# A change to a kernel

A Trainium2 kernel in raw Bass. Each change is traced through the code before it is run; then its result is given, and at the end why.

## The inputs

From the reference program:

~~~python
D_MODEL = 1024
BATCH = 1
SEQ = 128
DEPTH = 2
DEC_BATCH = 1
DEC_SEQ = 512
PAST_LEN = 128
GRID_W = 64
Q_BLOCK = 128
ROPE_BASE = 10000.0
NORM_EPS = 1e-6
HA = 4
DA = 64
HB = 4
NOPE = 64
ROPE_B = 32
VB = 128
Q_LORA = 192
KV_LORA = 128
HC = 8
NC = 64
W_LORA = 64
A_LORA = 64
G_LORA = 128
WKV_LN_EPS = 64e-5
WKV_DECAY_SCALE = 0.606531
HD = 8
PD = 64
G_SSM = 2
NS = 64
CHUNK = 128
D_INNER = HD * PD
CONV_CH = D_INNER + 2 * G_SSM * NS
F_FF = 2816
A_COLS = 3 * HA * 2 * DA
B_COLS = Q_LORA + KV_LORA + ROPE_B
C_COLS = 3 * HC * NC + 2 * W_LORA + 2 * A_LORA + G_LORA
D_COLS = D_INNER + CONV_CH + HD
MIX_WIDTH = HA * 2 * DA + HB * VB
kernel_name = 'hybrid_diffusion_trunk_step'
~~~

The reference program's inputs, by name, type and shape:

~~~text
x_prompt: float32 [1, 128, 1024]
x_sample: float32 [1, 512, 1024]
cache_l0_k: float32 [1, 4, 128, 128]
cache_l0_v: float32 [1, 4, 128, 128]
cache_l0_ckv: float32 [1, 128, 128]
cache_l0_kpe: float32 [1, 128, 32]
state_l1_wkv_fwd: float32 [1, 8, 64, 64]
state_l1_wkv_bwd: float32 [1, 8, 64, 64]
state_l1_ssm_fwd: float32 [1, 8, 64, 64]
state_l1_ssm_bwd: float32 [1, 8, 64, 64]
c: float32 [1, 1024]
c_ctx: float32 [1024]
ada_w_0: float32 [1024, 6144]
ada_b_0: float32 [6144]
norm1_0: float32 [1024]
norm2_0: float32 [1024]
ffn_up_0: float32 [1024, 5632]
ffn_conv_w_0: float32 [3, 5632]
ffn_conv_b_0: float32 [5632]
ffn_down_0: float32 [2816, 1024]
l0_w_in: float32 [1024, 1888]
l0_lambda_q1: float32 [64]
l0_lambda_k1: float32 [64]
l0_lambda_q2: float32 [64]
l0_lambda_k2: float32 [64]
l0_subln: float32 [128]
l0_q_norm: float32 [192]
l0_w_uq: float32 [192, 384]
l0_kv_norm: float32 [128]
l0_w_ukv: float32 [128, 768]
l0_w_out: float32 [1024, 1024]
ada_w_1: float32 [1024, 6144]
ada_b_1: float32 [6144]
norm1_1: float32 [1024]
norm2_1: float32 [1024]
ffn_up_1: float32 [1024, 5632]
ffn_conv_w_1: float32 [3, 5632]
ffn_conv_b_1: float32 [5632]
ffn_down_1: float32 [2816, 1024]
l1_w_in: float32 [1024, 3208]
l1_mu: float32 [1920]
l1_w0: float32 [2, 512]
l1_w2: float32 [2, 64, 512]
l1_a0: float32 [2, 512]
l1_a2: float32 [2, 64, 512]
l1_g2: float32 [128, 512]
l1_k_k: float32 [512]
l1_k_a: float32 [512]
l1_r_k: float32 [8, 64]
l1_ln_w: float32 [512]
l1_ln_b: float32 [512]
l1_conv_w: float32 [3, 768]
l1_conv_b: float32 [768]
l1_A_log: float32 [2, 8]
l1_dt_bias: float32 [2, 8]
l1_D: float32 [2, 8]
l1_gnorm: float32 [512]
l1_w_out: float32 [1024, 1024]
norm_f: float32 [1024]
~~~

## The kernel

This version passes the check below. Parts that the changes do not touch are left out, as marked.

~~~python
import math
from contextlib import ExitStack
import numpy as np
import concourse.bass as bass
from concourse import mybir
F32 = mybir.dt.float32
F32R = mybir.dt.float32r
ALU = mybir.AluOpType
ACT = mybir.ActivationFunctionType
AXX = mybir.AxisListType.X
P = 128
D = 1024
KT = D // P
# ... lines 14 to 55 left out
def build(nc, t_in, t_out):
# ... lines 57 to 59 left out
    with ctx:
# ... lines 61 to 151 left out
        def sg(name):
            if name not in S:
                S[name] = sem(name)
            return S[name]
# ... lines 156 to 186 left out
        def project_split(pe, pair, wh, wl, xh, xl, nk, before=None, p1=P, toks=HALF, cut=NT // 2):
# ... lines 188 to 324 left out
        out_parts = lambda l: WP * (2 * l + NF * l)
# ... lines 326 to 412 left out
        def out_w_hi(act, l, b, part):
# ... lines 414 to 416 left out
            w = SLOT // WP
# ... lines 418 to 421 left out
        def out_w_lo(dve, l, b, part):
# ... lines 423 to 425 left out
            w = SLOT // WP
            at = SLOT * (n % RING) + w * part
            dve.tensor_tensor(wl_b[:, at:at + w], ring[:, at:at + w],
                              wh_b[:, SLOT * b + w * part:SLOT * b + w * part + w].bitcast(F32), ALU.subtract)\
                .then_inc(sg("w_lo"), 1)
        def wout0_pe(pe):
# ... lines 432 to 437 left out
                w[b] = v(wh_b, SLOT * b), v(wl_b, SLOT * (n % RING))
            def operands(k):
                if k % 2 == 0:
                    pe.wait_ge(sg("w_lo"), k // 2 + 1)
                pe.wait_ge(sg("x_lo"), out_tiles(0) + k + 1)
            def unit(u, before=None):
                m, a, b = units[u]
                if u >= 2:
                    pe.wait_ge(sg("res_done"), RES0[s] + u - 1)
                wh, wl = w[m // 4]
                c = P * (m % 4)
                project_split(pe, u % 2, lambda k: wh[:, k, c:c + P], lambda k: wl[:, k, c:c + P], xl, xh, KT, before,
                              toks=HALF if b - a == NT else ((a, b),), cut=NT // 2 if b - a == NT else CUT)\
                    .then_inc(sg("res_prod"), 1)
            block(0)
            unit(0, operands)
            batch_turn(pe, 1)
            for u in range(1, 4):
                unit(u)
            released.append((sg("res_prod"), RES0[s] + 4))
            block(1)
            pe.wait_ge(sg("w_lo"), 2 * WP)
            for u in range(4, 8):
                unit(u)
            unit(8, lambda k: part_sum(pe, s, 0) if k == 4 else None)
            part_turn(pe, s, 0)
            for u in range(9, 12):
                unit(u)
            released.append((sg("res_prod"), RES0[s] + 12))
        def wout_pe(pe, s, begun):
            units = res_units(s)
            v = lambda buf, slot: buf[:, SLOT * slot:SLOT * slot + SLOT].rearrange("p (k c) -> p k c", k=KT)
            assert begun is not None
            w = {0: (ow2_b[:, :].rearrange("p (k c) -> p k c", k=KT), v(wl_b, wout_first[1] % RING))}
            def unit(u, before=None):
                m, a, b = units[u]
                pe.wait_ge(sg("res_done"), RES0[s] + u - 1)
                wh, wl = w[m // 4]
                c, c_hi = P * (m % 4), P * (m % 4) - (256 if m < 4 else 0)
                project_split(pe, u % 2, lambda k: wh[:, k, c_hi:c_hi + P], lambda k: wl[:, k, c:c + P], oh2, ol2, KT, before,
                              toks=HALF if b - a == NT else ((a, b),), cut=NT // 2 if b - a == NT else CUT)\
                    .then_inc(sg("res_prod"), 1)
            pe.wait_ge(sg("x_lo"), out_tiles(2) + KT)
            pe.wait_ge(sg("w_lo"), out_parts(1) + WP)
            for u in range(2, 4):
                unit(u)
            released.append((sg("res_prod"), RES0[s] + 4))
            next_block(pe)
            w[1] = v(wh_b, 1), v(wl_b, (wout_first[1] + 1) % RING)
            pe.wait_ge(sg("w_lo"), out_parts(1) + 2 * WP)
            for u in range(4, 8):
                unit(u)
            unit(8, lambda k: part_sum(pe, s, 0) if k == 4 else None)
            part_turn(pe, s, 0)
            for u in range(9, 12):
                unit(u)
            released.append((sg("res_prod"), RES0[s] + 12))
        def wout_act(act, s, shift):
            for u in range(8):
                res_square(act, s, u)
                if u < 2:
                    for part in (2 * u, 2 * u + 1):
                        out_w_hi(act, s // 2, 1, part)
                if u == 3:
                    for part in range(WP):
                        w_hi_act(act, s // 2, 0, part, WP)
            part_root(act, s, 0)
            for t in range(KT):
                part_hi(act, s, 0, t, shift)
                if t in (2, 4):
                    res_square(act, s, 6 + t // 2 + 1)
            res_square(act, s, 10)
            res_square(act, s, 11)
            part_root(act, s, 1)
            for t in range(KT):
                part_hi(act, s, 1, t, shift)
        def wout_dve(dve, s, gate, gain, shift, ch):
            for u in range(8):
                if u >= 4:
                    w_lo_dve(dve, s // 2, 0, u - 4, WP)
                if u >= 1:
                    res_add(dve, s, u - 1)
                residual_dve(dve, s, u, gate, early_psum if u >= 4 else spair if s == 0 or u >= 2 else pair_ap)
                if u < 2:
                    for part in (2 * u, 2 * u + 1):
                        out_w_lo(dve, s // 2, 1, part)
            part_spread(dve, s, 0, ch)
            residual_dve(dve, s, 8, gate, early_psum)
            def beside(t):
                if t in (2, 4):
                    u = 8 + t // 2
                    res_add(dve, s, u - 1)
                    residual_dve(dve, s, u, gate, early_psum)
            part_tiles(dve, s, 0, gain, shift, beside)
            res_add(dve, s, 10)
            residual_dve(dve, s, 11, gate, early_psum)
            part_spread(dve, s, 1, ch)
            part_tiles(dve, s, 1, gain, shift)
            dve.wait_ge(sg("res_done"), RES0[s + 1])
        tk = area(W0)
        G_b = tk(FT * NT)
        G = lambda t, a=0, b=NT: tile(G_b, t, a, b)
        cacc = tk(4 * NT)
        def conv3_dve(dve, acc, psrc, w0, w2, ch, final=None):
            for i, (a, b) in enumerate(SEG):
                ch(dve.scalar_tensor_tensor(acc(a + 1, b), psrc(a, b - 1), w0, acc(a + 1, b), ALU.mult, ALU.add))
            for i, (a, b) in enumerate(SEG):
                ins = dve.scalar_tensor_tensor(acc(a, b - 1), psrc(a + 1, b), w2, acc(a, b - 1), ALU.mult, ALU.add)
                if i == 1 and final is not None:
                    ins.then_inc(final, 1)
                else:
                    ch(ins)
        wh_b = rounded("w_hi", "work", W0 + (FT + 4) * NT, 2 * SLOT)
        assert W0 + (FT + 4) * NT + 2 * SLOT <= WN
        wl_b = rounded("w_lo", "ring", 0, RING * SLOT)
        oh2_b, ol2_b = rounded("o_hi", "work", W0, KT * NT), rounded("o_lo", "work", W0 + KT * NT, KT * NT)
        ow2_b = rounded("o_w_hi", "work", W0 + 2 * KT * NT, SLOT // 2)
        oh2 = lambda t, a=0, b=NT: tile(oh2_b, t, a, b)
        ol2 = lambda t, a=0, b=NT: tile(ol2_b, t, a, b)
        xh_b, xl_b = rounded("x_hi_r", "merged", 0, KT * NT), rounded("x_lo_r", "work", 0, KT * NT)
        xh = lambda t, a=0, b=NT: tile(xh_b, t, a, b)
        xl = lambda t, a=0, b=NT: tile(xl_b, t, a, b)
        gl_b = rounded("g_lo", "work", W0, FT * NT)
        gh_conv, gh_stat = rounded("g_hi_conv", "work", W0 + FT * NT, 4 * NT), rounded("g_hi_stat", "stat", 0, 2 * NT)
        gl = lambda t, a=0, b=NT: tile(gl_b, t, a, b)
        def gh(t, a=0, b=NT):
            for buf, n in ((gh_stat, 2), (xl_b, KT), (xh_b, KT), (gh_conv, 4)):
                if t < n:
                    return tile(buf, t, a, b)
                t -= n
        NF = FT // 2 + KT
        wout_first = [[n for n, b in enumerate(blocks) if b[0] == "wout"][2 * l] for l in range(2)]
        f_first = [[n for n, b in enumerate(blocks) if b[0] == "up"][FT // 2 * l] for l in range(2)]
        def w_hi_act(act, l, f, part, parts):
            n = f_first[l] + f
            if part == 0:
                act.wait_ge(full[n % RING], 16 * parts_before[n % RING][n + 1])
                if f >= 2:
                    act.wait_ge(*released[n - 2])
            w = (SLOT if f < FT // 2 else FT * P) // parts
            act.activation(wh_b[:, SLOT * (f % 2) + w * part:SLOT * (f % 2) + w * part + w],
                           ring[:, SLOT * (n % RING) + w * part:SLOT * (n % RING) + w * part + w], ACT.Copy)\
                .then_inc(sg("w_hi"), 1)
            w_parts["act"] += 1
        def w_lo_dve(dve, l, f, part, parts):
            n = f_first[l] + f
            w_parts["dve"] += 1
            dve.wait_ge(sg("w_hi"), w_parts["dve"])
            w = (SLOT if f < FT // 2 else FT * P) // parts
            at = SLOT * (n % RING) + w * part
            dve.tensor_tensor(wl_b[:, at:at + w], ring[:, at:at + w],
                              wh_b[:, SLOT * (f % 2) + w * part:SLOT * (f % 2) + w * part + w].bitcast(F32), ALU.subtract)\
                .then_inc(sg("w_lo"), 1)
        w_parts = {"act": 0, "dve": 0}
        WP = 4
        PARTS_AT = ((0,), (1, 2), (3,), ())
        def split_block(pe, l, f):
            n = f_first[l] + f
            w = next_block(pe)
            kt, width = blocks[n][1][0][1], blocks[n][1][0][4]
            pe.wait_ge(sg("w_lo"), out_parts(l) + WP * (2 + f + 1))
            v = lambda buf, slot: buf[:, SLOT * slot:SLOT * slot + kt * width].rearrange("p (k c) -> p k c", k=kt)
            return v(wh_b, f % 2), v(wl_b, n % RING)
        def ffn_pe(pe, l):
            s = 2 * l
            for b in range(FT // 2):
# ... lines 604 to 654 left out
        def ffn_act(act, l, shift):
            for m in range(FT):
                for half in range(2):
# ... lines 658 to 664 left out
                    for part in PARTS_AT[n % 4]:
                        w_hi_act(act, l, m // 2 + 1, part, WP)
# ... lines 667 to 675 left out
            for u in range(8):
                if u >= 1:
                    for part in range(WP):
                        w_hi_act(act, l, FT // 2 + u, part, WP)
# ... lines 680 to 692 left out
        def ffn_dve(dve, l, gain, shift, ch):
# ... lines 694 to 696 left out
            for m in range(FT):
                for half in range(2):
# ... lines 699 to 703 left out
                    for part in PARTS_AT[n % 4]:
                        w_lo_dve(dve, l, m // 2 + 1, part, WP)
# ... lines 706 to 715 left out
            for u in range(8):
                if u < 7:
                    for part in range(WP):
                        w_lo_dve(dve, l, FT // 2 + u + 1, part, WP)
# ... lines 720 to 2295 left out
        def post_lo(eng, t):
            eng.wait_ge(sg("x_hi"), out_tiles(2) + POST_TILES.index(t) + 1)
            eng.tensor_tensor(ol2(t), merged(t), oh2(t).bitcast(F32), ALU.subtract).then_inc(sg("x_lo"), 1)
        def post_w_lo(eng, p):
            eng.wait_ge(sg("w_hi"), out_parts(1) + p + 1)
            eng.tensor_tensor(post_w(wl_b, post_at, 512, p), post_w(ring, post_at, 512, p),
                              post_w(ow2_b, 0, 256, p).bitcast(F32), ALU.subtract).then_inc(sg("w_lo"), 1)
# ... lines 2303 to 2319 left out
                for a, b in SEG:
                    ins = mm(pe, pair_ap(2, a, b), blk[:, :], bonus_b[j][:, a:b])
                ins.then_inc(sg("bonus"), 1)
            def sums(j):
                if j == 0:
                    pe.wait_ge(sg("y_centred"), 2)
                pe.wait_ge(sg("st_used"), st0[j])
                pe.wait_ge(sg("st_sq"), sq0[j] + 1)
                token_sums(pe, 3, sqb[:, (sq0[j] % 2) * NT:(sq0[j] % 2) * NT + NT], blk2, True, True).then_inc(sg("st_sum"), 1)
            def turn(j):
                pe.wait_ge(sg("st_rep"), st0[j] + 1)
                turn_back(pe, 3, st0[j] % 2).then_inc(sg("st_turned"), 1)
            def unit(u, ks):
                if 4 in ks:
                    pe.wait_ge(sg("y_centred"), 3 + u)
                    if u == 0:
                        units["w"] = next_block(pe)
                for k in ks:
                    if k < 4:
                        pe.wait_ge(sg("y_gated"), k + 1)
                    for a, b in SEG:
                        ins = mm(pe, pair_ap(u, a, b), units["w"][:, k, P * u:P * u + P], merged(k, a, b), k == 4, k == 3)
                if 3 in ks:
                    ins.then_inc(sg("res_prod"), 1)
            for j in range(4):
                mean(j)
            for j in range(4):
                gates(j)
                sums(j)
                unit(j % 2, ((4, 5), (4, 5), (0,), (1,))[j])
                turn(j)
                bonus(j)
                unit(j % 2, ((6, 7), (6, 7), (1,), (0,))[j])
            unit(0, (2, 3))
            unit(1, (2, 3))
            return units["w"]
        def post_act(act):
            def square(j):
                act.wait_ge(sg("y_centred"), j + 1)
                act.wait_ge(sg("st_sum"), sq0[j] - 1)
                act.activation(sqb[:, (sq0[j] % 2) * NT:(sq0[j] % 2) * NT + NT], merged(j), ACT.Square).then_inc(sg("st_sq"), 1)
            square(0)
            post_hi_act(act, 4)
            post_hi_act(act, 5)
            for j in range(4):
                act.wait_ge(sg("gates"), j + 1)
                act.activation(gates_b[j][:, :], pair_ap(2), ACT.Copy).then_inc(sg("gate_read"), 1)
                if j < 3:
                    square(j + 1)
                act.wait_ge(sg("st_sum"), sq0[j] + 1)
                act.wait_ge(sg("st_rep"), st0[j] - 1)
                act.activation(root(st0[j], 2), bank(6, NCH * 2), ACT.Sqrt, bias=small[:, 18:19], scale=1.0 / 64)\
                    .then_inc(sg("st_root"), 1)
                if j == 0:
                    post_hi_act(act, 6)
                    post_hi_act(act, 7)
                else:
                    if j < 3:
                        post_w_hi_act(act, 2 * j - 2)
                        post_w_hi_act(act, 2 * j - 1)
                    post_hi_act(act, j - 1)
            post_hi_act(act, 3)
        def post_dve(dve, ch):
            for j in range(4):
                dve.wait_ge(sg("y_mean"), j + 1)
                dve.scalar_tensor_tensor(merged(j), pair_ap(MEAN_PAIR[j]), -1.0 / 64, merged(j), ALU.mult, ALU.add)\
                    .then_inc(sg("y_centred"), 1)
            for j in range(4):
                dve.scalar_tensor_tensor(bonus_b[j][:, :], r_(j), pc("r_k", j), k_(j), ALU.mult, ALU.mult)\
                    .then_inc(sg("rk_ready"), 1)
            for j in range(4):
                dve.wait_ge(sg("st_root"), st0[j] + 1)
                ch(dve.reciprocal(root(st0[j], 2), root(st0[j], 2)))
                spread(dve, st0[j], st0[j] % 2, 2).then_inc(sg("st_rep"), 1)
                dve.wait_ge(sg("st_turned"), st0[j] + 1)
                dve.scalar_tensor_tensor(merged(j), merged(j), pc("ln_w", j), pair_ap(3), ALU.mult, ALU.mult).then_inc(sg("st_used"), 1)
                dve.wait_ge(sg("bonus"), j + 1)
                dve.tensor_tensor(bonus_b[j][:, :], pair_ap(2), v_(j), ALU.mult).then_inc(sg("bonus_read"), 1)
                dve.wait_ge(sg("st_used"), st0[j] + 1)
                dve.wait_ge(sg("bonus_read"), j + 1)
# ... lines 2400 to 2417 stand in the diff
                    post_lo(dve, 3)
            w_parts["dve"] += WP
            dve.wait_ge(sg("y_gated"), 4)
        block = ctx.enter_context(nc.Block())
        @block.tensor
        def _(pe):
            pe.wait_ge(sg("cond_silu"), 1)
            ada_products(pe, 0, range(KT))
            ada_products(pe, 1, range(KT))
            norm_sum(pe)
            ada_products(pe, 2, range(KT))
            norm_turn(pe)
            ada_turn(pe, 0)
            ada_turn(pe, 1)
            ada_products(pe, 3, range(KT))
            ada_turn(pe, 2)
            ada_turn(pe, 3)
            mix0_pe(pe)
            leave_phase(pe, PE_)
            att_pe(pe, 0)
            up0_pe(pe)
            att_pe(pe, 1)
            wout0_pe(pe)
            ffn_pe(pe, 0)
            leave_phase(pe, PE_)
            mix1_pe(pe)
            ssd_prep_pe(pe)
            ssd_pe(pe)
            leave_phase(pe, PE_)
            wkv_pe(pe)
            leave_phase(pe, PE_)
            begun = post_pe(pe)
            wout_pe(pe, 2, begun)
            ffn_pe(pe, 1)
            part_sum(pe, 3, 1)
            part_turn(pe, 3, 1)
        @block.scalar
        def _(act):
            act.wait_ge(sg("par_loaded"), 16)
            act.wait_ge(sg("eps_ready"), 1)
            act.activation(cond_b[:, COND0:COND0 + 32 * KT].rearrange("p (k c) -> p k c", k=KT)[:, :, 0:2], pc("cond", 0, 16).rearrange("p (k c) -> p k c", c=2), ACT.Silu)\
                .then_inc(sg("cond_silu"), 1)
            act.wait_ge(sg("x_loaded"), 16 * 2)
            norm_act(act, lambda t, c: mod(0, 0, t, c))
            mix0_act(act)
            leave_phase(act, ACT_)
            att_act(act, 0)
            up0_act(act)
            att_act(act, 1)
            wout_act(act, 0, lambda t, c: mod(0, 3, t, c))
            ffn_act(act, 0, lambda t, c: mod(1, 0, t, c))
            leave_phase(act, ACT_)
            part_root(act, 1, 1)
            for t in range(KT):
                part_hi(act, 1, 1, t, lambda t, c: mod(1, 0, t, c))
            mix1_act(act)
            ssd_prep_act(act)
            ssd_act(act)
            leave_phase(act, ACT_)
            wkv_act(act)
            leave_phase(act, ACT_)
            post_act(act)
            act.wait_ge(sg("stored"), SCAN_STORED + 16)
            wout_act(act, 2, lambda t, c: mod(1, 3, t, c))
            ffn_act(act, 1, None)
            part_root(act, 3, 1)
        @block.vector
        def _(dve):
            ch = Chain(dve, "vector_chain")
            for col, val in ((16, EPS), (17, 1e-12), (18, 64e-5), (19, 1.0)):
                ch(dve.memset(small[:, col:col + 1], val))
            ch(dve.memset(cond_b[:, :], 0.0))
            dve.memset(ones[:, :], 1.0).then_inc(sg("eps_ready"), 1)
            dve.wait_ge(sg("par_loaded"), 16)
            dve.wait_ge(sg("x_loaded"), 16 * 2)
            ch(dve.tensor_tensor(group_sum, ident[:, 0:2 * BATCH], ident[:, 32:32 + 2 * BATCH], ALU.add))
            for g in (64, 96):
                ch(dve.tensor_tensor(group_sum, group_sum, ident[:, g:g + 2 * BATCH], ALU.add))
            ada_take_rows(dve, 0)
            for t in range(1, 7):
                norm_add(dve, t)
            def other_rows():
                for n in range(1, ADA_FIRST):
                    ada_take_rows(dve, n)
                    ada_take_cols(dve, n - 1)
                ada_take_cols(dve, ADA_FIRST - 1)
                dve.wait_ge(sg("ada_taken"), ADA_FIRST)
                ada_gain(dve, 0, 0, ch)
            norm_dve(dve, g_eff(0), ch, other_rows)
            mix0_dve(dve, ch)
            leave_phase(dve, DVE_)
            att_dve(dve, 0, ch)
            up0_dve(dve, ch)
            att_dve(dve, 1, ch)
            dve.wait_ge(sg("ada_taken"), ADA_FIRST + 2)
            for l, i in ((0, 1), (1, 0), (1, 1)):
                ada_gain(dve, l, i, ch)
            wout_dve(dve, 0, lambda t, c: mod(0, 2, t, c), g_eff(1), lambda t, c: mod(0, 3, t, c), ch)
            ffn_dve(dve, 0, g_eff(2), lambda t, c: mod(1, 0, t, c), ch)
            leave_phase(dve, DVE_)
            part_spread(dve, 1, 1, ch)
            part_tiles(dve, 1, 1, g_eff(2), lambda t, c: mod(1, 0, t, c))
            mix1_dve(dve, ch)
            ssd_prep_dve(dve, ch)
            ssd_dve(dve, ch)
            leave_phase(dve, DVE_)
            wkv_dve(dve, ch)
            leave_phase(dve, DVE_)
            post_dve(dve, ch)
            dve.wait_ge(sg("stored"), SCAN_STORED + 16)
            wout_dve(dve, 2, lambda t, c: mod(1, 2, t, c), g_eff(3), lambda t, c: mod(1, 3, t, c), ch)
            ffn_dve(dve, 1, lambda t, c: pc("norm_f", t), None, ch)
            part_spread(dve, 3, 1, ch)
            part_tiles(dve, 3, 1, lambda t, c: pc("norm_f", t), None)
        outs = [0]
        @block.gpsimd
        def _(pool):
            con = t_in["const"]
            cs = lambda name, p0=0, p1=P: con[p0:p1, CC[name][0]:CC[name][0] + CC[name][1]]
            def store(dst, src):
                pool.dma_start(dst, src).then_inc(sg("stored"), 16)
                outs[0] += 1
            pool.dma_start(par[:, :], t_in["params"]).then_inc(sg("par_loaded"), 16)
            pool.dma_start(ident[:, :], cs("ident")).then_inc(sg("x_loaded"), 16)
            pool.dma_start(h_b[:, :].rearrange("p (t n) -> p t n", n=NT), t_in["xT"].rearrange("(t p) n -> p t n", p=P))\
                .then_inc(sg("x_loaded"), 16)
            pool.wait_ge(sg("ada_rows"), ADA_FIRST)
            for dst, src in ((blk[:, :], cs("blk")), (cosA, cs("cosA")), (sinA, cs("sinA")), (cosB, cs("cosB")), (sinB, cs("sinB")), (rotA, cs("rotA")), (rotB, cs("rotB")),
                             (wuq[:, 0:384], t_in["l0_w_uq"][0:P, :]), (wuq[0:64, 384:768], t_in["l0_w_uq"][P:QL, :]),
                             (wukv, t_in["l0_w_ukv"]),
                             (v_b[:, 2048:2560].rearrange("p (h d) -> p h d", h=4), t_in["cv"].rearrange("h t d -> t h d")),
                             (ckv_b[:, NL:NT], t_in["cckvT"]), (kpe_b[64:QK, NL:NT], t_in["ckpeT"])):
                pool.dma_start(dst, src).then_inc(sg("m0_loaded"), 16)
            pool.dma_start(k_b[:, :].rearrange("p (h n) -> p h n", h=4)[:, :, NL:NT], t_in["ckT"].rearrange("h d t -> d h t"))\
                .then_inc(sg("m0_loaded"), 16)
            pool.dma_start(rt_b[:, 0:P], cs("ident")).then_inc(sg("m0_loaded"), 16)
            pool.dma_start(rt_b[:, P:2 * P], cs("ident")).then_inc(sg("m0_loaded"), 16)
            leave_phase(pool, POOL_)
            store(t_out["k"].rearrange("h d t -> d h t"), k_b[:, :].rearrange("p (h n) -> p h n", h=4)[:, :, KP0:NK])
            store(t_out["v"], v_b[:, 2560:3072])
            store(t_out["ckv"], ckv_b[:, KP0:NK])
            store(t_out["kpe"], kpe_b[64:QK, KP0:NK])
            pool.wait_ge(sg("stored"), 16 * outs[0])
            up0_pool(pool)
            leave_phase(pool, POOL_)
            for dst, src in ((c_reset, cs("reset")), (c_sel, cs("sel6")), (c_rmask, cs("rmask")), (c_gm, cs("gmask")),
                             (sst, t_in["ssm0"])):
                pool.dma_start(dst, src).then_inc(sg("ssd_loaded"), 16)
            for dst, src in ((w2s, t_in["l1_w2"].rearrange("i r n -> (i r) n")), (a2s, t_in["l1_a2"].rearrange("i r n -> (i r) n")),
                             (g2s, t_in["l1_g2"])):
                pool.dma_start(dst, src).then_inc(sg("lora_loaded"), 16)
            pool.wait_ge(sg("lora_loaded"), 48)
            first_sum_pool(pool, Chain(pool, "pool_chain"))
            ssd_pool(pool, ((c_reset2, cs("reset65")), (c_wmask, cs("wmask")), (c_wlev, cs("wlev")), (c_id64, cs("id64")),
                            (s0_b, t_in["wkv0"])))
            leave_phase(pool, POOL_)
            store(t_out["ssm"], sst)
            assert SCAN_STORED == 16 * outs[0]
# ... lines 2576 to 2581 stand in the diff
                    pool.wait_ge(sg("norm_scaled"), part_count(3, p, t + 3))
                    store(t_out["yT"][P * t:P * t + 4 * P, a:b].rearrange("(t p) n -> p t n", p=P),
                          hn_b[:, NT * t:NT * t + 4 * NT].rearrange("p (t n) -> p t n", n=NT)[:, :, a:b])
            pool.wait_ge(sg("stored"), 16 * outs[0])
        WKV_LEFT = 4
        first_after_wkv = max(n for n, b in enumerate(blocks) if b[0] == "win") + 1
        @block.sync
        def _(sp):
            for n, (_, parts) in enumerate(blocks):
                if n == first_after_wkv:
                    sp.wait_ge(phase, 4 * WKV_LEFT)
                if n >= RING:
                    sp.wait_ge(*released[n - RING])
                for src, kt, c0, width, row in parts:
                    dst = ring[:, (n % RING) * SLOT:(n % RING) * SLOT + kt * row].rearrange("p (k c) -> p k c", k=kt)
                    sp.dma_start(dst[:, :, c0:c0 + width], src).then_inc(full[n % RING], 16)
def pack_columns(v):
    return np.ascontiguousarray(np.asarray(v).reshape(-1, P).T)
def shape_constants():
    at, n = const_columns()
    out = np.zeros((P, n), np.float32)
    def put(name, a):
        c, w = at[name]
        a = np.asarray(a, np.float32)
        out[:a.shape[0], c:c + w] = a.reshape(a.shape[0], w)
    i = np.arange(P)
    put("ident", np.eye(P))
    put("blk", (i[:, None] // 64 == i[None, :] // 64))
    pos = np.arange(NL)
    row, col = (pos // 64).astype(np.float32), (pos % 64).astype(np.float32)
    def tables(dim, reps, offset):
        quarter = dim // 4
        inv = (np.float32(10000.0) ** (-np.arange(quarter, dtype=np.float32) / np.float32(quarter))).astype(np.float32)
        cos, sin = np.zeros((P, NL), np.float32), np.zeros((P, NL), np.float32)
        rot = np.zeros((P, P), np.float32)
        for r in range(reps):
            for part, ps in enumerate((row, col)):
                for m in range(quarter):
                    ang = (ps * inv[m]).astype(np.float32)
                    a = offset + r * dim + part * 2 * quarter + m
                    b = a + quarter
                    cos[a] = cos[b] = np.cos(ang)
                    sin[a], sin[b] = -np.sin(ang), np.sin(ang)
                    rot[b, a] = rot[a, b] = 1.0
        return cos, sin, rot
    for x, args in (("A", (DA, 2, 0)), ("B", (ROPE, 1, NOPE))):
        cos, sin, rot = tables(*args)
        put("cos" + x, cos), put("sin" + x, sin), put("rot" + x, rot)
    s, t = i[:, None], i[None, :]
    put("gmask", np.stack([t >= s, t <= s], 1))
    s, t = i[:, None] % 64, np.arange(64)[None, :]
    put("wmask", np.concatenate([t > s, t >= s, t < s, t <= s], 1))
    lev = []
    for d in range(2):
        for b in range(6):
            w = 1 << b
            same = (s // (2 * w)) == (t // (2 * w))
            lower = same & (s % (2 * w) >= w) & (t % (2 * w) < w)
            upper = same & (s % (2 * w) < w) & (t % (2 * w) >= w)
            lev.append(lower if (d == 0) != (b == 0) else upper)
    put("wlev", np.concatenate(lev, 1))
    put("id64", s == t)
    put("reset65", np.tile((np.arange(650) % 65 != 0)[None], (P, 1)))
    put("reset", np.tile((np.arange(NT) % P != 0)[None], (P, 1)))
    sel6, rmask = np.zeros((P, 6, P)), np.zeros((P, 8))
    for d, base in enumerate((0, 32)):
        for part in range(3):
            for hd in range(8):
                row = base + 8 * part + hd
                sel6[row, 3 * d + hd // 4] = 1
                sel6[row, 3 * d + 2, 64 * (hd // 4):64 * (hd // 4) + 64] = 1
                rmask[row, hd % 4] = 1
                rmask[row, 4], rmask[row, 5] = -(part >= 1), -(part >= 2)
    put("sel6", sel6), put("rmask", rmask)
    return out
A_ROWS = (3 * 512 + 128, 3 * 512 + 256)
def lay_out(inp):
    f = {k: np.asarray(v) for k, v in inp.items()}
    at, n = param_columns()
    par = np.zeros((P, n), np.float32)
# ... lines 2662 to 2728 left out
~~~

## The check

Each version is built for the chip and then run in the instruction-level simulator with its race detector on. The run must end, and the outputs must be finite and agree with the reference within bounds. A version can fail by a data race, a semaphore race, a deadlock, NaN or inf, wrong values, a read of memory that it has not written, or a refusal by the build. The simulator fills memory that was never written with NaN and refuses most reads of bytes that still belong to an earlier tile. The race detector takes semaphore waits and drains, with what follows from them, as order. Queue order serves between TensorE's matmuls and transposes, except in the row-tile case below; on another engine it does not order a compute instruction's write after an earlier compute instruction's read, whatever the distance. It also counts as data races, when nothing orders them, two engines on one PSUM bank and 32-partition quadrant, reads included; two matmuls from different row tiles of one tiling mode into one bank and quadrant; and two Pool instructions in which different Q7 cores both read or both write the same 16 partitions, the cores being counted from each operand's start partition. A wait on an engine's compute instruction covers its earlier compute instructions. Most reads of SBUF or PSUM bytes last written under another tensor's name are refused, padding included.

## Change 1, to the kernel above

~~~diff
--- before.py
+++ after.py
@@ -2400,18 +2400,9 @@
                 ch(dve.scalar_tensor_tensor(merged(j), merged(j), pc("ln_b", j), bonus_b[j][:, :], ALU.add, ALU.add))
                 dve.wait_ge(sg("gate_read"), j + 1)
                 dve.tensor_tensor(merged(j), merged(j), gates_b[j][:, :], ALU.mult).then_inc(sg("y_gated"), 1)
-                if j == 0:
-                    post_lo(dve, 4)
-                    post_lo(dve, 5)
-                    post_lo(dve, 6)
-                    post_lo(dve, 7)
                 if j == 1:
-                    post_w_lo(dve, 0)
-                    post_w_lo(dve, 1)
                     post_lo(dve, 0)
                 if j == 2:
-                    post_w_lo(dve, 2)
-                    post_w_lo(dve, 3)
                     post_lo(dve, 1)
                 if j == 3:
                     post_lo(dve, 2)
@@ -2576,6 +2567,10 @@
             wkv_pool(pool)
             leave_phase(pool, POOL_)
             store(t_out["wkv"], sf_b)
+            for t in range(4, KT):
+                post_lo(pool, t)
+            for p in range(WP):
+                post_w_lo(pool, p)
             pool.wait_ge(sg("stored"), 16 * outs[0])
             for p, (a, b) in enumerate(PARTS):
                 for t in range(0, KT, 4):
~~~

### Trace

1. Hunk by hunk.
   - Hunk 1 (`post_dve`): removes `post_lo` for tiles 4 to 7 at j == 0, `post_w_lo` parts 0 and 1 at j == 1, and parts 2 and 3 at j == 2. `post_lo` of tiles 0 to 3 stays on the Vector queue. Buffers: `ol2`, `merged`, `oh2`, `wl_b`, `ring`, `ow2_b`. Semaphores: `x_hi`, `w_hi`, `x_lo`, `w_lo`.
   - Hunk 2 (Pool block): after `store(t_out["wkv"], sf_b)` and before the wait on `stored`, adds `post_lo(pool, t)` for t = 4..7 and `post_w_lo(pool, p)` for p = 0..3. Same buffers and semaphores, no PSUM bank.

2. Legality on Pool. The operands are `ol2(t), merged(t), oh2(t).bitcast(F32)` and `post_w(wl_b, ...)`, `post_w(ring, ...)`, `post_w(ow2_b, ...)`. `rounded(...)` places these buffers in "work" and "ring", and `merged` is likewise not read through `bank` or `pair_ap`. None is PSUM, which is the memory the Trainium skill forbids to GpSimd. An elementwise subtract of two SBUF inputs is ordinary Pool work, if slow. No refusal follows from these lines.

3. Can Pool stall in a cycle? Its first new wait is `x_hi >= out_tiles(2) + POST_TILES.index(t) + 1`. ACT issues `post_hi_act` for 4 and 5 after `square(0)`, for 6 and 7 at j = 0, then w_hi parts 0 and 1 at j = 1 and parts 2 and 3 at j = 2. Those ACT steps wait on `y_centred`, `gates`, `st_sum` and `st_rep`, which come from DVE and PE. The later ACT and DVE wait is `stored >= SCAN_STORED + 16`, met by the wkv store that Pool issues before the new loops. Pool therefore does not hold back what it waits for. No cycle.

4. Inputs of the new Pool reads. `oh2(t)` and `ow2_b` are written by ACT and signalled by `x_hi` and `w_hi`, on which Pool waits. `merged(4..7)` was finished before the phase change, and Pool has its own `leave_phase(pool, POOL_)`. `ring` at `post_at` must have landed for ACT to split it; waiting on the `w_hi` increment brings that order to Pool. The bodies of `post_w_hi_act` and `post_w` are left out, but the removed DVE calls rested on the same waits. No read-before-write is visible.

5. Does Pool's write to `ol2` or `wl_b` land on another engine's data? `post_w_lo` writes back over the block's ring slot, whose high half ACT has already copied. Tiles 4 to 7 of `ol2` were written in DVE's post phase before any wait on the wkv store, and Pool issues its writes after the same phase change. The Pool instructions also do not consume each other's results: tiles 4 to 7 are separate columns and the four weight parts are separate pieces. No conflict between Q7 cores arises, since core k serves the same partitions every time.

6. `x_lo` now has two producers: Pool for four tiles, DVE for four. Can the mix release PE early? The only consumer printed for this phase is `pe.wait_ge(sg("x_lo"), out_tiles(2) + KT)`. KT = 8, and 4 + 4 = 8, so every increment is needed. Later increments belong to normalisation tiles, whose path runs through `part_sum` at unit 8, after this PE wait. This count closes: the wait orders PE after all eight tiles, and orders later reuse of `merged` after Pool's reads.

7. `w_lo` receives the same question. FT = 2816 / 128 = 22, so NF = 11 + 8 = 19. `out_parts(1) = 4 * (2 + 19) = 84`. In `wout_pe`, PE waits `w_lo >= 84 + 4 = 88` before unit 2, which reads block 0's `wl_b`, and later `>= 92` before unit 4. Parts 85 to 88 were meant to be the four `post_w_lo` increments, now on Pool. The next four come from DVE in `wout_dve`:
   `if u < 2: for part in (2 * u, 2 * u + 1): out_w_lo(dve, s // 2, 1, part)`.
   Before the change, all eight sat on one queue, with block 0's four first. Now the first four are Pool's and the next four DVE's.

8. Is there any order between Pool's four and DVE's four? At the end of `post_dve`, DVE runs `w_parts["dve"] += WP`, which is builder bookkeeping, then waits `y_gated >= 4`, an increment of its own. The vector block next waits `stored >= SCAN_STORED + 16`. That store is issued before Pool's loops, so its completion says nothing about `post_w_lo`.

   In `wout_dve(dve, 2, ...)`, u = 0 calls `residual_dve` on unit 0 and then `out_w_lo` for parts 0 and 1. u = 1 takes unit 1 and then parts 2 and 3. Units 0 and 1 come from `unit(0, (2, 3))` and `unit(1, (2, 3))` at the end of `post_pe`, whose printed waits are on `y_gated`, `y_centred` and the statistics semaphores, never on `w_lo` or `x_lo`. The PE waits on those two stand after it, in `wout_pe`.

9. Could ACT's `out_w_hi` supply the order? ACT passes `post_act` and the `stored` wait, then squares units 0 and 1, splitting two parts of block 1 after each. Nothing printed on that path waits on a Pool increment after the store. The opening waits of `out_w_hi` and `out_w_lo` (lines 414 to 425) are left out. Block 1 uses `wh_b` slot 1 and ring slot `(wout_first[1] + 1) % RING`, not block 0's slot, so its data needs nothing from the four Pool parts.

10. A schedule: `w_lo` stands at 84 and Pool lags with parts 2 and 3 unfinished, so Pool has added 2. DVE finishes `out_w_lo` parts 0 and 1 at u = 0, adding 2. The value is 88. If all eight `x_lo` increments are in, which precede `post_w_lo` on Pool, PE passes and reads block 0's `wl_b` parts 2 and 3 while Pool has yet to write them. DVE's four alone could also reach 88. The wait for 88 can thus be met by different sets of increments.

11. Timing may well let Pool finish early, as its inputs are ready by j = 2, and the values could come out right. A detector that counts only semaphore order still sees increments of Pool and DVE unordered under the threshold 88. The resulting unordered `wl_b` access is a consequence of the same ambiguous wait.

12. Weighing: operands, deadlock and `x_lo` close. The `w_lo >= 88` wait does not, on the printed lines. The forecast is a semaphore race on `w_lo`, with the data race on `wl_b` as the second possible label.

Verdict before the run: it fails with a semaphore race (chance of passing: 9 in 100).

### Result

The version failed with a semaphore race.

~~~text
SemaphoreRace: DVE (I-21021) increments semaphore 153:w_lo from 88 to 89 and is not ordered after PE (I-12107)'s wait for it >= 88, which can be met by Pool (I-22175) (incremented it to 85), Pool (I-22177) (incremented it to 86), Pool (I-22179) (incremented it to 87), Pool (I-22181) (incremented it to 88) and also by Pool (I-22175) (incremented it to 85), Pool (I-22177) (incremented it to 86), Pool (I-22179) (incremented it to 87) and this update: on hardware the wait may pass after either.
~~~

## Trying a fix

Steps 8 and 10 found this fault: the four Pool instructions raise `w_lo` to 85 through 88, PE waits for 88, and DVE's unordered increment from 88 to 89 could stand in for Pool's last one. DVE must count Pool's four before adding its own.

~~~diff
--- before.py
+++ after.py
@@ -2409,4 +2409,5 @@
                     post_lo(dve, 3)
             w_parts["dve"] += WP
+            dve.wait_ge(sg("w_lo"), out_parts(1) + WP)
             dve.wait_ge(sg("y_gated"), 4)
         block = ctx.enter_context(nc.Block())
~~~

Before its new wait for 88, DVE has added nothing past 84, so only Pool's four can meet it. DVE's later increments then follow everything PE's wait counts, and the wait for 92 keeps its order. Pool needs only `x_hi` and `w_hi`, which ACT raises without DVE's later work, so no cycle shows. A hidden data race in the left-out buffer layout is the remaining risk. Chance of passing: 88 in 100.

The patched version passed the check.

The run confirms that the patch closes the race on `w_lo`, and the check found no second fault behind it; the patched version was not run on a chip. It cures the fault and keeps all eight moved calls on Pool. "DVE must count Pool's four" is too strong: increments ordered after PE's wait would also do. DVE gives up overlapping unit 0's `residual_dve` with Pool's parts; a wait just before the first `out_w_lo` would keep that.

## Why change 1 failed

The rule is that of the race detector: an increment that a wait for at least a count did not count, and that could stand in for one it counted, is safe only when it is ordered after the wait, or after the increments that the wait counted. Before the change DVE issued the four `post_w_lo` parts of block 0 and then the four `out_w_lo` parts of block 1, so one engine's order gave the second kind of order.

A chip is exposed too: the Trainium skill's architecture page calls the engines independent processors that synchronize only through semaphores, so PE could read a `wl_b` part that Pool has not written. Harm on a chip: not run.

The trace in hindsight. The forecast of a semaphore race was right. Steps 7, 8 and 10 decide it and hold, except for an aside in step 10: of the eight `x_lo` increments only Pool's four precede `post_w_lo` on Pool, and the other four are DVE's. The schedule in step 10 does not need the aside. The message confirms the base of 84, since Pool's first increment made 85. Step 10 supposes two Pool and two DVE increments; the message names three and one, the same ambiguity. Step 11's guess that Pool may finish early matches the printed counts. Steps 4 and 9 rested on left-out bodies; the result supports step 9, as no hidden wait ordered the two engines. The second label, a data race on `wl_b`, is absent from the patched version, where 88 needs all four Pool parts.

To carry over. When some increments of a shared counting semaphore move to another engine, check for every intermediate threshold that each increment it does not count, from whichever engine, is ordered after the wait or after the increments that the wait counted; a wait for the full total of both does not protect an earlier wait.
